# A change to a kernel

A Trainium2 kernel in raw Bass. Each change is traced through the code before it is run; then its result is given, and at the end why.

## The inputs

From the reference program:

~~~python
D_MODEL = 1024
BATCH = 1
SEQ = 256
DEPTH = 2
SSD_HEADS = 16
SSD_HEAD_DIM = 64
SSD_INNER = SSD_HEADS * SSD_HEAD_DIM
SSD_GROUPS = 2
SSD_STATE = 128
SSD_CONV = 4
SSD_CHUNK = 128
SSD_CONV_CH = SSD_INNER + 2 * SSD_GROUPS * SSD_STATE
DT_MIN = 1e-3
DT_MAX = 1e-1
SGU_WIDTH = 1024
SGU_GROUPS = 8
SGU_GROUP_DIM = SGU_WIDTH // SGU_GROUPS
SGU_CHUNK = 128
MLA_HEADS = 16
MLA_Q_RANK = 256
MLA_KV_RANK = 128
MLA_NOPE = 64
MLA_ROPE = 32
MLA_V = 64
MLA_QK = MLA_NOPE + MLA_ROPE
MLA_WIDTH = MLA_HEADS * MLA_V
ATTN_BLOCK = 128
ROPE_BASE = 10000.0
N_BRANCH = 3
IN_SSD = 2 * SSD_INNER + 2 * SSD_GROUPS * SSD_STATE + SSD_HEADS
IN_SGU = 2 * SGU_WIDTH
IN_MLA = MLA_Q_RANK + MLA_KV_RANK + MLA_ROPE
IN_GATE = N_BRANCH * D_MODEL
N_IN = IN_SSD + IN_SGU + IN_MLA + IN_GATE
FFN_DENSE = 2816
N_EXPERTS = 8
TOP_K = 2
FFN_EXPERT = 3584
N_DENSE = (DEPTH + 1) // 2
N_MOE = DEPTH // 2
EPS = 1e-6
LN_EPS = 1e-5
kernel_name = 'hybrid_ssd_sgu_mla_moe_block'
~~~

The reference program's inputs, by name, type and shape:

~~~text
x: float32 [1, 256, 1024]
mix_norm_g: float32 [2, 1024]
w_in: float32 [2, 1024, 8112]
conv_w: float32 [2, 4, 1536]
conv_b: float32 [2, 1536]
dt_bias: float32 [2, 16]
a_log: float32 [2, 16]
d_skip: float32 [2, 16]
ssd_norm_g: float32 [2, 1024]
sgu_ln_g: float32 [2, 1024]
sgu_ln_b: float32 [2, 1024]
sgu_w: float32 [2, 8, 128, 128]
sgu_b: float32 [2, 8, 128]
q_norm_g: float32 [2, 256]
w_uq: float32 [2, 256, 1536]
kv_norm_g: float32 [2, 128]
w_ukv: float32 [2, 128, 2048]
q_head_g: float32 [2, 96]
k_head_g: float32 [2, 96]
w_br_ssd: float32 [2, 1024, 1024]
w_br_sgu: float32 [2, 1024, 1024]
w_br_mla: float32 [2, 1024, 1024]
w_out: float32 [2, 1024, 1024]
ffn_norm_g: float32 [2, 1024]
ffn_w_gate: float32 [1, 1024, 2816]
ffn_w_up: float32 [1, 1024, 2816]
ffn_w_down: float32 [1, 2816, 1024]
router_w: float32 [1, 1024, 8]
moe_w_gate: float32 [1, 8, 1024, 3584]
moe_w_up: float32 [1, 8, 1024, 3584]
moe_w_down: float32 [1, 8, 3584, 1024]
~~~

## The kernel

This version passes the check below. Parts that the changes do not touch are left out, as marked.

~~~python
from contextlib import ExitStack
import concourse.bass as bass
from concourse import mybir
ALU = mybir.AluOpType
ACT = mybir.ActivationFunctionType
F32 = mybir.dt.float32
I32 = mybir.dt.int32
F32R = mybir.dt.float32r
AX = mybir.AxisListType
P = 128
NT = 2
D = 1024
KD = D // P
DEPTH = 2
HEADS = 16
HD = 64
QK = 96
NOPE = 64
# ... lines 19 to 24 left out
N = 512
SLOT = KD * N
FFN_DENSE = 2816
FFN_EXPERT = 3584
EXPERTS = 8
MAX_ITEMS = 11
ITEM_SLOTS = 16
# ... lines 32 to 47 left out
N_CONST = _at
# ... lines 49 to 79 left out
    for kind, i in attention_order():
# ... lines 81 to 93 left out
        for panel, first in CLAIMED_BEFORE.items():
# ... lines 95 to 106 left out
        elif name in TURN_BANKS:
# ... lines 108 to 141 left out
    out, waiting = {}, ()
    for kind, i in attention_order():
# ... lines 144 to 166 left out
MOE_RING = 7
DENSE_PANELS = [(c, min(N, FFN_DENSE - c)) for c in range(0, FFN_DENSE, N)]
MOE_PANELS = [(c, N) for c in range(0, FFN_EXPERT, N)]
# ... lines 170 to 173 left out
MIXER_HI_SLOTS = 4
MIXER_AHEAD = 3
HI_SLOTS = 6
AHEAD = 4
# ... lines 178 to 182 left out
    order, before_job = [], {}
    use_of = {p[0]: use for use, p in enumerate(PANELS)}
    for job in JOBS:
        name, last = job[:-1], job[-1]
# ... lines 187 to 189 left out
        elif job in EARLY_PIECES:
# ... lines 191 to 217 left out
class Split:
    def __init__(self, widths):
        n = len(widths)
        self.widths = widths
        self.order = [("gate", 0), ("up", 0)]
# ... lines 223 to 225 left out
        self.at = {x: u for u, x in enumerate(self.order)}
        self.pieces = []
        self.first = []
        for u, (kind, i) in enumerate(self.order):
# ... lines 230 to 232 left out
            self.pieces += [(u, o, step, o + step == total) for o in range(0, total, step)]
        self.first.append(len(self.pieces))
    def through(self, kind, i):
        return self.first[self.at[(kind, i)] + 1]
DENSE = Split([w for _, w in DENSE_PANELS])
# ... lines 238 to 243 stand in the diff
MOE_SLOTS = (4, 5, 6, 2, 0, 1, 3)
SLOT_FREE_AFTER = {4: "yT_mla11", 5: "yT_mla11", 6: "br_mla11", 3: "out11"}
EACH_LAYER = {
# ... lines 247 to 252 left out
    "rows_hi_made": 1, "yT_hi_made": 16, "yT_lo_made": 4, "dt_exp": 1,
    "mixer_hi_made": len(MIXER_PIECES), "mixer_lo_made": len(MIXER_PIECES),
    "mixer_piece_used": sum(what == "piece" for what, _ in USED.values())}
DENSE_ADDS = {"panel_done": len(DENSE.order), "piece_used": len(DENSE.pieces) - len(DENSE.order),
# ... lines 257 to 263 stand in the diff
    def mark(self, ins):
        self.n += 1
        ins.then_inc(self.sem, 1)
    def sync(self):
        self.eng.wait_ge(self.sem, self.n)
    def link(self, ins):
        self.mark(ins)
        self.sync()
def hybrid_trunk(nc, A, out):
    with ExitStack() as ctx:
        def sb(name, shape, dt=F32):
            return ctx.enter_context(nc.sbuf_tensor(name, shape, dt))
        x = sb("x", [P, NT, D])
        rows_of = sb("rows_of", [P, EXPERTS, 2], I32)
# ... lines 278 to 280 left out
        const = sb("const", [P, N_CONST])
# ... lines 282 to 287 left out
        small = sb("small", [P, 512])
# ... lines 289 to 292 left out
        item_tab = sb("item_tab", [1, ITEM_SLOTS + 1], I32)
# ... lines 294 to 296 left out
        ps = ctx.enter_context(nc.psum_tensor("ps", [P, 8, N], F32))
        fn_rows = nc.dram_tensor("fn_rows", (NT * P, D), F32, kind="Internal").ap()
        x_rows = nc.dram_tensor("x_rows", ((NT + 1) * P, D), F32, kind="Internal").ap()
# ... lines 300 to 309 left out
        at = RING * SLOT
# ... lines 311 to 313 left out
        kT, _ = piece(at, HEADS, NT * P)
        xin, at = piece(at, 2, 2, NT * P + TAPS - 1)
        xc, at = piece(at, CONV_CHUNKS, NT * P)
        qT, _ = piece(at, HEADS, NT * P)
        xh, at = piece(at, NT, D)
        tmp, _ = piece(at_conv + KD * NT * P, HEADS * QK)
        key_sq, _ = piece(at_conv + KD * NT * P, NT * HEADS * NOPE)
        xs, at = piece(at, NT, D)
        o, _ = piece(at, NT, D)
        q, at = piece(at, NT, HEADS * QK)
        at += 48
        at_k = at
        k, at = piece(at, NT, HEADS * QK)
        v, at = piece(at, NT, HEADS, HD)
        prob, _ = piece(at, 2, N)
        probT, _ = piece(at + 2 * N, 2, N)
        lat, _ = piece(at, NT, LAT_DT)
        sgu_wT, _ = piece(at, 8, P)
        mt, at = piece(at, 4, N)
        xn, _ = piece(at, NT, D)
        u, at = piece(at, NT, D)
        vs, at = piece(at, NT, D)
        sgu_raw, _ = piece(at, 8, P)
        cbm, _ = piece(at + 8 * P, 4, P)
        at_yT = at
        yT, at = piece(at, KD, NT * P)
        adt_wide, _ = piece(at_yT + 12 * P, NT, P)
        latT, _ = piece(at, 3, NT * P)
        b_tok, _ = piece(at + 3 * NT * P, 2, P)
        gate, at = piece(at, NT, N)
        prev, _ = piece(at, 2, N)
        xd, _ = piece(at + 2 * N, D)
        merged, at = piece(at, NT, D)
        at_mixer_hi = at
        assert at + MIXER_HI_SLOTS * D <= free
        at = MOE_RING * SLOT
        fn, at = piece(at, NT, D)
        at_sg = at
        sg, at = piece(at, NT, N)
        at_h = at
        h, at = piece(at, NT, N)
        at_xg = at
        xg, at = piece(at, KD, P)
        at_y = at
        rows_, at = piece(at, D)
        pick, at = piece(at, NT, P)
        wpick, at = piece(at, NT, P)
        at_place = at
        at += NT * P
        items, at = piece(at, 8, ITEM_SLOTS * EXPERTS)
        pos_item, at = piece(at, NT, ITEM_SLOTS)
        route, at = piece(at, 12, NT, EXPERTS)
        def over(name, base, at, shape):
            return nc.alloc_sbuf_tensor_at(name, [P] + shape, F32R, offset=base + 4 * at)
        w_lo = [over(f"w_lo{s}", arena_base, s * SLOT, [SLOT]) for s in range(MOE_RING)]
        w_item = items[:, 7, 0:NT * (ITEM_SLOTS + 1)].rearrange("p (t i) -> p t i", t=NT)
# ... lines 370 to 384 left out
        hid_hi = over("hid_hi", arena_base, at, [NT, N])
        hid_lo = over("hid_lo", arena_base, at + NT * N, [NT, N])
# ... lines 387 to 389 left out
        w_hi = over("w_hi", arena_base, at, [HI_SLOTS, D])
        at += HI_SLOTS * D
        found, at = piece(at, EXPERTS, 3)
        goes_to, at = piece(at, EXPERTS, 2)
# ... lines 394 to 432 left out
        found_by = slot_words[:].rearrange("p (e t c) -> p e t c", e=EXPERTS, t=NT)
# ... lines 434 to 439 left out
        ident = cst("ident", P)
        tri = cst("tri", P)
        before = cst("before", P)
# ... lines 443 to 452 left out
        def sem(name):
            return ctx.enter_context(nc.semaphore(name))
        const_in = sem("const_in")
        setup_done = sem("setup_done")
        go = sem("go")
        begun = sem("begun")
        stored = sem("stored")
        vec_in = sem("vec_in")
        vec_used = sem("vec_used")
# ... lines 462 to 468 stand in the diff
        x_back = sem("x_back")
        ring_full = [sem(f"ring_full{s}") for s in range(MOE_RING)]
        ring_used = [sem(f"ring_used{s}") for s in range(MOE_RING)]
        arrived = sem("arrived")
        numbers = [arrived.num]
        def local(name):
            s = sem(name)
            numbers.append(s.num)
            return s
        bank_full = local("bank_full")
        bank_free = [local(f"bank_free{b}") for b in range(8)]
        dve_steps = local("dve_steps")
        small_in = local("small_in")
        dt_in = local("dt_in")
        S = {name: local(name) for name in (
            "squared", "mean_made", "rooted", "normed", "conv_made", "silu_made", "dt_neg", "dt_log", "a_exp",
            "adt_made", "tail_made", "cs_exp", "xs_made", "xd_made", "decay_made", "mt_made", "y_made", "ysq_made",
# ... lines 486 to 489 left out
            "frooted", "frs_made", "fn_made", "sg_made", "h_made", "t_full", "hid_hi_made", "hid_made",
# ... lines 491 to 497 stand in the diff
        bank_uses = [sum(bank_of(name) == b for name in JOBS) for b in range(8)]
# ... lines 499 to 549 left out
        def hidden_in(i, tiles):
            return slice(0, 2) if tiles == 2 else slice(i % 2, i % 2 + 1)
        def hidden_free(eng, split, i, tiles, past, before):
            if i > 2 - tiles:
                wait_panel(eng, split, "down", i - (1 if tiles == 2 else 2), past, before)
# ... lines 555 to 570 left out
        def begin(eng, turn):
            eng.wait_ge(go, turn)
            eng.sem_inc(begun, 1)
# ... lines 574 to 587 left out
        def _(sp):
# ... lines 589 to 654 left out
            for e in range(EXPERTS):
                for u in range(len(MOE.order)):
                    s, n = moe_slot(u), u // MOE_RING
                    if e == 0 and n == 0 and s in SLOT_FREE_AFTER:
                        sp.wait_ge(bank_full, (DEPTH - 1) * len(JOBS) + JOB[SLOT_FREE_AFTER[s]] + 1)
                    sp.wait_ge(ring_used[s], e * ITEM_USES + uses0[s] + n + 1)
                    moe_panel(u, slice(e, e + 1))
            sp.wait_ge(routed, 1)
            n_items = sp.value_load(item_tab[0:1, ITEM_SLOTS:ITEM_SLOTS + 1], min_val=EXPERTS, max_val=MAX_ITEMS)
            with sp.Fori(STRAIGHT, n_items) as i:
                with sp.If(i < n_items - 1):
                    e2 = sp.value_load(item_tab[0:1, bass.ds(i + 1, 1)], min_val=0, max_val=EXPERTS - 1)
                    for u in range(len(MOE.order)):
# ... lines 668 to 679 stand in the diff
            pool.memset(xin[:, :, :, 0:TAPS - 1], 0.0).then_inc(setup_done, 1)
            pool.memset(ones, 1.0).then_inc(setup_done, 1)
            pool.memset(small[:], 0.0).then_inc(setup_done, 1)
            pool.wait_ge(setup_done, 4)
# ... lines 684 to 689 stand in the diff
            pool.wait_ge(S["fn_made"], 2)
            pool.dma_start(fn_rows.rearrange("(t p) d -> p t d", p=P), fn).then_inc(rows_stored, 16)
            pool.dma_start(x_rows[0:NT * P].rearrange("(t p) d -> p t d", p=P), x[:]).then_inc(rows_stored, 16)
            pool.dma_start(x_rows[NT * P:], x[:, 0, :]).then_inc(rows_stored, 16)
            pool.wait_ge(rows_stored, 48)
            for e in range(STRAIGHT):
                if e:
                    pool.wait_ge(S["slots_made"], e)
                    pool.wait_ge(S["y_hi_made"], 2 * e)
                    pool.indirect_dma_start(x_rows, bass.IndirectOffsetOnAxis(ap=rows_of[:, e - 1, 1:2], axis=0), rows_, None,
                                            compute_op=ALU.add).then_inc(rows_added, 16)
                pool.wait_ge(S["slots_made"], e + 2)
                pool.wait_ge(S["gathered"], 2 * e + 2)
                if e:
# ... lines 704 to 716 stand in the diff
        @block.tensor
        def _(pe):
            turn = [0]
            unreleased = []
# ... lines 721 to 734 left out
            def release():
                while unreleased:
                    s, signal, n = unreleased.pop(0)
                    pe.wait_ge(signal, n)
                    pe.sem_inc(ring_used[s], 1)
# ... lines 740 to 749 left out
            def both(a_hi, a_lo):
# ... lines 751 to 757 stand in the diff
                def turn_hidden(i):
                    pe.wait_ge(S["h_made"], before["h_made"] + hidden_past + i + 1)
                    for t in range(tiles):
# ... lines 761 to 769 stand in the diff
                        pe.wait_ge(S["hid_made"], before["hid_made"] + hidden_past + i)
                    if kind == "down" and at_ == 0:
                        pe.wait_ge(S["hid_made"], before["hid_made"] + hidden_past + i + 1)
                    if before["lo_made"] + pieces_past + c >= 0:
                        pe.wait_ge(S["lo_made"], before["lo_made"] + pieces_past + c + 1)
                    hi, lo = w_hi[:, c % HI_SLOTS, 0:n], w_lo[s][:, at_:at_ + n]
                    for t in range(tiles):
                        if kind == "down":
                            j = at_ // D
                            a_hi, a_lo = (a[:, hidden_in(i, tiles), :][:, t, j * P:(j + 1) * P] for a in (hid_hi, hid_lo))
                            for half in range(2):
                                cs_ = slice(half * N, (half + 1) * N)
# ... lines 782 to 1110 left out
            E8 = EXPERTS
            pe.matmul(ps[:, 1, 0:E8], before, chosen[:, 0, :], start=True, stop=True)
            pe.matmul(ps[:, 1, E8:2 * E8], before, chosen[:, 1, :], start=True, stop=False)
            pe.matmul(ps[:, 1, E8:2 * E8], ones, chosen[:, 0, :], start=False, stop=True).then_inc(S["ranks"], 1)
            pe.matmul(ps[:, 4, 0:E8], ones, chosen[:, 0, :], start=True, stop=False)
            pe.matmul(ps[:, 4, 0:E8], ones, chosen[:, 1, :], start=False, stop=True).then_inc(S["totals"], 1)
            stay_awake(3, w_hi[:, 0, :], 5)
            def gather(picks):
                pe.wait_ge(S["picked"], picks)
                for c in range(KD):
                    for t in range(NT):
                        last = pe.matmul(ps[:, 6 + c // 4, c % 4 * P:(c % 4 + 1) * P], fn[:, t, c * P:(c + 1) * P],
# ... lines 1123 to 1135 stand in the diff
                              start=False, stop=True).then_inc(S["scattered"], 1)
            def turn_weights(weights):
                pe.wait_ge(S["w_picked"], weights)
                for t in range(NT):
                    last = pe.transpose(ps[:, 3, t * P:(t + 1) * P], wpick[:, t, :], ident)
                last.then_inc(S["wpickT_full"], 1)
            def find_rows(e):
                pe.wait_ge(S["table_made"], 1)
                pe.wait_ge(S["picked"], e + 1)
                if e:
                    pe.wait_ge(S["slots_made"], e)
# ... lines 1147 to 1154 stand in the diff
                        last.then_inc(S["gathered"], 1)
            def straight_block(e):
                def in_panels(c):
                    if e == 0 and c == 1:
                        pe.wait_ge(S["xg_lo_made"], 2)
                    if e == 0 and c == MOE.first[MOE.at[("gate", 2)]]:
# ... lines 1161 to 1186 stand in the diff
            for e in range(STRAIGHT):
                pe.wait_ge(S["xg_lo_made"], e + 2 if e else 1)
# ... lines 1189 to 1205 stand in the diff
                give(name, act.activation(out_ap, in_ap, ACT.Copy))
            def lead(hi, s, at_, n):
                act.activation(hi, slots[s][:, at_:at_ + n], ACT.Copy).then_inc(S["hi_made"], 1)
            def ffn(split, tiles, slot_of, wait_full, before, at_end=None, early=0, past=0, scale=None):
                made = [early]
                hidden_past = past * len(split.widths)
                def full(c, u, first):
                    if first:
                        wait_full(u)
                    hi_free(act, split, c, past, before)
                def ahead(upto):
                    split_pieces(act, split, made, upto, slot_of, lead, full)
                for i, width in enumerate(split.widths):
                    ahead(split.through("gate", i) + AHEAD)
                    wait_panel(act, split, "gate", i, past, before)
                    if hidden_past + i:
                        act.wait_ge(S["h_made"], before["h_made"] + hidden_past + i)
                    if scale is None:
                        ins = act.activation(sg[:, 0:tiles, 0:width], ps[:, 0:tiles, 0:width], ACT.Silu)
                    else:
                        for t in range(tiles):
                            ins = act.activation(sg[:, t, 0:width], ps[:, t, 0:width], ACT.Silu, scale=scale[:, t:t + 1])
                    ins.then_inc(S["sg_made"], 1)
                    ahead(turned_before(split, i, tiles) + AHEAD)
                    act.wait_ge(S["t_full"], before["t_full"] + hidden_past + i + 1)
                    hidden_free(act, split, i, tiles, past, before)
                    act.activation(hid_hi[:, hidden_in(i, tiles), 0:width], ps[:, 2:2 + tiles, 0:width], ACT.Copy
                                   ).then_inc(S["hid_hi_made"], 1)
                ahead(len(split.pieces))
                if at_end:
                    at_end()
# ... lines 1237 to 1471 left out
            def lead_first(c):
                u, at_, n, _ = MOE.pieces[c]
# ... lines 1474 to 1487 left out
            for t in range(NT):
                act.activation(fn[:, t, :], x[:, t, :], ACT.Copy, scale=frs[:, t:t + 1]).then_inc(S["fn_made"], 1)
# ... lines 1490 to 1502 stand in the diff
                act.wait_ge(S["xg_made"], hh + 1)
                act.activation(xg_hi[:, 4 * hh:4 * hh + 4, :], xg[:, 4 * hh:4 * hh + 4, :], ACT.Copy
# ... lines 1505 to 1530 stand in the diff
                begin(act, item)
                def more_full(u):
                    s = moe_slot(u)
# ... lines 1534 to 1550 stand in the diff
            mark, link, sync = chain.mark, chain.link, chain.sync
# ... lines 1552 to 1559 stand in the diff
            def ffn(split, tiles, slot_of, before, after=None, tokens=None, early=0, past=0, scale=None, first_ahead=AHEAD):
# ... lines 1561 to 1567 stand in the diff
                    ahead(split.through("up", i) + (AHEAD if i else first_ahead))
                    dve.wait_ge(S["sg_made"], before["sg_made"] + hidden_past + i + 1)
                    wait_panel(dve, split, "up", i, past, before)
                    if hidden_past + i:
                        dve.wait_ge(S["t_full"], before["t_full"] + hidden_past + i)
                    if scale is None:
                        ins = dve.tensor_tensor(h[:, 0:tiles, 0:width], ps[:, 2:2 + tiles, 0:width], sg[:, 0:tiles, 0:width],
                                                ALU.mult)
                    else:
                        for t in range(tiles):
                            ins = dve.scalar_tensor_tensor(h[:, t, 0:width], ps[:, 2 + t, 0:width], scale[:, t:t + 1],
                                                           sg[:, t, 0:width], ALU.mult, ALU.mult)
                    ins.then_inc(S["h_made"], 1)
                    if tokens and i == len(split.widths) - 1:
                        tokens()
                    ahead(turned_before(split, i, tiles) + AHEAD)
                    hidden_free(dve, split, i, tiles, past, before)
                    dve.wait_ge(S["hid_hi_made"], before["hid_hi_made"] + hidden_past + i + 1)
                    dve.tensor_tensor(hid_lo[:, hidden_in(i, tiles), 0:width], ps[:, 2:2 + tiles, 0:width],
                                      hid_hi[:, hidden_in(i, tiles), 0:width].bitcast(F32), ALU.subtract).then_inc(S["hid_made"], 1)
                    if i == len(split.widths) - 1:
                        ahead(len(split.pieces))
                    if after:
                        after(i)
# ... lines 1592 to 1996 left out
            dve.tensor_tensor(r_w, r_w, spread(col("ffn", 0, KD), EXPERTS), ALU.mult)
# ... lines 1998 to 2005 left out
            def r(n):
                return route[:, n]
# ... lines 2008 to 2029 left out
            for t in range(NT):
                ins = dve.tensor_scalar(pick[:, t, :], slot_no, r(7)[:, t, 0:1], chosen[:, t, 0:1], ALU.is_equal, ALU.mult)
            ins.then_inc(S["picked"], 1)
            total = r(11)[:, 0, :]
            dve.wait_ge(S["totals"], 1)
# ... lines 2035 to 2042 left out
            def places_of(e):
                return [r(0)[:, t, e:e + 1] for t in range(NT)]
            def weights_of(e):
# ... lines 2046 to 2052 stand in the diff
                    ins = dve.tensor_scalar(pick[:, t, :], slot_no, pos[t], None, ALU.is_equal)
                ins.then_inc(S["picked"], 1)
            def place_tokens(pos):
                for t in range(NT):
                    ins = dve.tensor_scalar(wpick[:, t, :], slot_no, pos[t], None, ALU.is_equal)
                ins.then_inc(S["w_picked"], 1)
            def take_tokens(gathered):
                for hh in range(2):
                    dve.wait_ge(S["gathered"], gathered + hh + 1)
                    dve.tensor_tensor(xg[:, 4 * hh:4 * hh + 4, :], by(ps[:, 6 + hh], h=P), spread(col("ffn", 4 * hh, 4), P),
                                      ALU.mult).then_inc(S["xg_made"], 1)
            def rest_of_tokens(hi_made):
                dve.wait_ge(S["xg_hi_made"], hi_made)
                dve.tensor_tensor(xg_lo[:], xg, xg_hi[:].bitcast(F32), ALU.subtract).then_inc(S["xg_lo_made"], 1)
            def rest_of_y(hi_made):
                for half in range(2):
# ... lines 2069 to 2082 stand in the diff
            def rank_second_blocks():
                link(dve.tensor_scalar(big, total, float(P), None, ALU.is_gt))
                link(dve.tensor_scalar(rank, cst("expert", E8), 0.0, float(E8), ALU.mult, ALU.add))
                for e in range(1, E8):
                    link(dve.tensor_tensor(rank[:, e:E8], rank[:, e:E8], big[:, e - 1:e].to_broadcast([P, E8 - e]), ALU.add))
                number = by(cst("item", ITEM_SLOTS * E8), h=E8)
                link(dve.tensor_tensor(grid[0], number, repeat(rank, ITEM_SLOTS), ALU.is_equal))
                link(dve.tensor_tensor(grid[0], grid[0], repeat(big, ITEM_SLOTS), ALU.mult))
            def second_block_tokens(t):
                link(dve.tensor_tensor(grid[2], grid[0], repeat(r(0)[:, t, :], ITEM_SLOTS), ALU.mult))
# ... lines 2093 to 2101 stand in the diff
                link(dve.tensor_reduce(expert_of, grid[1], AX.X, ALU.add))
                link(dve.tensor_reduce(items[:, 6, 0:1], big, AX.X, ALU.add))
                link(dve.tensor_scalar(items[:, 6, 0:1], items[:, 6, 0:1], float(EXPERTS), None, ALU.add))
                link(dve.tensor_copy(item_tab[0:1, 0:ITEM_SLOTS], expert_of[0:1, :]))
                dve.tensor_copy(item_tab[0:1, ITEM_SLOTS:ITEM_SLOTS + 1], items[0:1, 6, 0:1]).then_inc(routed, 1)
            def weigh_tokens():
# ... lines 2108 to 2110 left out
                dve.tensor_copy(small[:, 509:510], small[:, 510:511]).then_inc(S["table_made"], 1)
            def take_rows(e):
                spare = own_token[:, NT:NT + 1]
                dve.wait_ge(S["indexed"], e + 1)
                link(dve.tensor_copy(found[:, e, :], ps[:, 3, 0:3]))
                mark(dve.tensor_copy(goes_to[:, e, 0:1], found[:, e, 0:1]))
                link(dve.scalar_tensor_tensor(goes_to[:, e, 1:2], found[:, e, 2:3], spare, found[:, e, 0:1],
# ... lines 2118 to 2123 stand in the diff
                dve.tensor_tensor(xg_lo[:, 4 * hh:4 * hh + 4, :], xg[:, 4 * hh:4 * hh + 4, :],
                                  xg_hi[:, 4 * hh:4 * hh + 4, :].bitcast(F32), ALU.subtract).then_inc(S["xg_lo_made"], 1)
# ... lines 2126 to 2138 left out
            for e in range(STRAIGHT):
                def after(i):
                    if i == 0 and e == 0:
                        weigh_tokens()
                    if i == 2:
                        if e == 0:
                            take_rows(0)
# ... lines 2146 to 2153 stand in the diff
                        second_block_tokens(e - 1)
                    if i == 2 and e == 3:
                        list_second_blocks()
                    if i == len(MOE_PANELS) - 1:
# ... lines 2158 to 2166 stand in the diff
            n_items = dve.value_load(item_tab[0:1, ITEM_SLOTS:ITEM_SLOTS + 1], min_val=EXPERTS, max_val=MAX_ITEMS)
# ... lines 2168 to 2192 stand in the diff
        "moe_w_gate", "moe_w_up", "moe_w_down"]
# ... lines 2194 to 2225 left out
~~~

## The check

Each version is built for the chip and then run in the instruction-level simulator with its race detector on. The run must end, and the outputs must be finite and agree with the reference within bounds. A version can fail by a data race, a semaphore race, a deadlock, NaN or inf, wrong values, a read of memory that it has not written, or a refusal by the build. The simulator fills memory that was never written with NaN and refuses most reads of bytes that still belong to an earlier tile. The race detector takes semaphore waits and drains, with what follows from them, as order. Queue order serves between TensorE's matmuls and transposes, except in the row-tile case below; on another engine it does not order a compute instruction's write after an earlier compute instruction's read, whatever the distance. It also counts as data races, when nothing orders them, two engines on one PSUM bank and 32-partition quadrant, reads included; two matmuls from different row tiles of one tiling mode into one bank and quadrant; and two Pool instructions in which different Q7 cores both read or both write the same 16 partitions, the cores being counted from each operand's start partition. A wait on an engine's compute instruction covers its earlier compute instructions. Most reads of SBUF or PSUM bytes last written under another tensor's name are refused, padding included.

## Change 1, to the kernel above

~~~diff
--- before.py
+++ after.py
@@ -238,6 +238,7 @@
 MOE = Split([w for _, w in MOE_PANELS])
 EARLY = 4
 STRAIGHT = EXPERTS - 1
+EARLY_RESTS = 2
 BLOCKS_MORE = MAX_ITEMS - EXPERTS
 assert len(MOE.pieces) % HI_SLOTS == 0 and EARLY <= MOE.first[1]
 SCATTER_BANKS = (6, 7, 1, 3)
@@ -257,7 +258,7 @@
               "hi_made": len(DENSE.pieces), "lo_made": len(DENSE.pieces)}
 DENSE_ADDS.update({name: len(DENSE.widths) for name in ("sg_made", "h_made", "t_full", "hid_hi_made", "hid_made")})
 NOTHING = dict.fromkeys(DENSE_ADDS, 0)
-CLEARED = dict(NOTHING, hi_made=-EARLY, lo_made=-EARLY)
+CLEARED = dict(NOTHING, hi_made=-EARLY, lo_made=-EARLY_RESTS)
 class Chain:
     def __init__(self, eng, sem):
         self.eng, self.sem, self.n = eng, sem, 0
@@ -462,7 +463,7 @@
         x_made = sem("x_made")
         zeros_made = sem("zeros_made")
         routed = sem("routed")
-        finished = sem("finished")
+        last_rows = sem("last_rows")
         rows_stored = sem("rows_stored")
         rows_in = sem("rows_in")
         rows_added = sem("rows_added")
@@ -491,7 +492,7 @@
             "mixer_hi_made", "mixer_lo_made", "mixer_piece_used", "h_hi_made", "h_lo_made",
             "yT_hi_made", "yT_lo_made", "hi_made", "lo_made", "piece_used", "panel_done", "hT_hi_made", "hT_lo_made",
             "first_tile_made", "mean_inverted", "second_normed", "picked", "w_picked", "y_hi_made", "gathered", "xg_made", "xg_hi_made", "xg_lo_made", "wpickT_full", "wpickT_made",
-            "y_copied", "scattered", "added", "dt_exp", "table_made", "indexed", "slots_made", "totals",
+            "y_copied", "half_done", "found_made", "scattered", "added", "dt_exp", "table_made", "indexed", "slots_made", "totals",
             "logits", "chosen", "ranks", "gap_made", "gap_exp")}
         assert numbers == list(range(numbers[0], numbers[0] + len(numbers)))
         cleared = range(numbers[0], numbers[-1] + 1)
@@ -668,12 +669,6 @@
                         s, n = moe_slot(u), u // MOE_RING
                         sp.wait_ge(ring_used[s], (i + 1) * ITEM_USES + (uses0[s] + n + 1))
                         moe_panel(u, bass.ds(e2, 1))
-            for half in range(2):
-                for t in range(NT):
-                    sp.wait_ge(finished, 2 * half + t + 1)
-                    cs_ = slice(half * N, (half + 1) * N)
-                    sp.dma_start(out[0, t * P:(t + 1) * P, cs_], x[:, t, cs_]).then_inc(stored, 16)
-            sp.wait_ge(stored, 64)
         @block.gpsimd
         def _(pool):
             pool.memset(vec[:], 0.0).then_inc(setup_done, 1)
@@ -684,6 +679,8 @@
             for s in range(MOE_RING):
                 pool.sem_inc(ring_used[s], 1)
             pool.sem_inc(vec_used, 1)
+            for _ in range(STRAIGHT):
+                pool.sem_inc(stored, 64)
             for L in range(1, DEPTH):
                 pool.wait_ge(x_made, 4 * L)
                 pool.memset(xin[:, :, :, 0:TAPS - 1], 0.0).then_inc(zeros_made, 1)
@@ -704,13 +701,20 @@
                     pool.wait_ge(rows_added, 16 * e)
                 pool.indirect_dma_start(rows_, None, fn_rows, bass.IndirectOffsetOnAxis(ap=rows_of[:, e + 1, 0:1], axis=0)
                                         ).then_inc(rows_in, 16)
-            pool.dma_start(x[:], x_rows[0:NT * P].rearrange("(t p) d -> p t d", p=P)).then_inc(x_back, 16)
             pool.wait_ge(routed, 1)
             n_items = pool.value_load(item_tab[0:1, ITEM_SLOTS:ITEM_SLOTS + 1], min_val=EXPERTS, max_val=MAX_ITEMS)
             pool.wait_ge(arrived, 3)
             pool.sem_clear(cleared)
             pool.sem_inc(go, STRAIGHT)
+            pool.wait_ge(last_rows, 2)
+            pool.indirect_dma_start(x_rows, bass.IndirectOffsetOnAxis(ap=rows_of[:, STRAIGHT - 1, 1:2], axis=0), rows_, None,
+                                    compute_op=ALU.add).then_inc(rows_added, 16)
+            pool.wait_ge(rows_added, 16 * STRAIGHT)
+            pool.dma_start(x[:], x_rows[0:NT * P].rearrange("(t p) d -> p t d", p=P)).then_inc(x_back, 16)
             with pool.Fori(STRAIGHT, n_items):
+                pool.wait_ge(S["slots_made"], 1)
+                pool.indirect_dma_start(rows_, None, fn_rows, bass.IndirectOffsetOnAxis(ap=rows_of[:, STRAIGHT, 0:1], axis=0)
+                                        ).then_inc(rows_in, 16)
                 pool.wait_ge(arrived, 3)
                 pool.sem_clear(cleared)
                 pool.sem_inc(go, 1)
@@ -751,7 +755,7 @@
                 return lambda kk, t: (a_hi[:, kk, t * P:(t + 1) * P], a_lo[:, kk, t * P:(t + 1) * P])
             hsplit, ssplit, ysplit = both(hT_hi, hT_lo), both(ssd_hi, yT_lo), both(yT_hi, yT_lo)
             def ffn(split, tiles, slot_of, lhs, acc, before, before_turn=None, before_down=None, past=0, in_first=None,
-                    turn_late=True):
+                    turn_late=True, by_halves=False):
                 n_panels = len(split.widths)
                 panels_past, pieces_past = past * len(split.order), past * len(split.pieces)
                 hidden_past = past * n_panels
@@ -761,9 +765,34 @@
                         for j in range(split.widths[i] // P):
                             last = pe.transpose(ps[:, 2 + t, j * P:(j + 1) * P], h[:, t, j * P:(j + 1) * P], ident)
                     last.then_inc(S["t_full"], 1)
+                def last_down_by_halves(c, u):
+                    s, i = slot_of(u), n_panels - 1
+                    a_hi, a_lo = (a[:, hidden_in(i, tiles), :][:, 0] for a in (hid_hi, hid_lo))
+                    pe.wait_ge(S["hid_made"], before["hid_made"] + hidden_past + i + 1)
+                    for half in range(2):
+                        cs_ = slice(half * N, (half + 1) * N)
+                        for j in range(4):
+                            if half == 0:
+                                pe.wait_ge(S["lo_made"], before["lo_made"] + pieces_past + c + j + 1)
+                            hi, lo = w_hi[:, (c + j) % HI_SLOTS, :], w_lo[s][:, j * D:(j + 1) * D]
+                            own = slice(j * P, (j + 1) * P)
+                            pe.matmul(acc(0, half), a_hi[:, own], hi[:, cs_], start=False, stop=False)
+                            pe.matmul(acc(0, half), a_hi[:, own], lo[:, cs_], start=False, stop=False)
+                            last = pe.matmul(acc(0, half), a_lo[:, own], hi[:, cs_], start=False, stop=(j == 3))
+                            if half == 1:
+                                last.then_inc(S["panel_done" if j == 3 else "piece_used"], 1)
+                            elif j == 3:
+                                last.then_inc(S["half_done"], 1)
+                            if half == 0 and j == 0:
+                                release()
+                    unreleased.append((s, S["panel_done"], before["panel_done"] + panels_past + u + 1))
                 for c, (u, at_, n, ends) in enumerate(split.pieces):
                     kind, i = split.order[u]
                     s, width = slot_of(u), split.widths[i]
+                    if by_halves and kind == "down" and i == n_panels - 1:
+                        if at_ == 0:
+                            last_down_by_halves(c, u)
+                        continue
                     if turn_late and kind == "gate" and i == 1 and at_ == 0:
                         pe.wait_ge(S["sg_made"], before["sg_made"] + hidden_past + 1)
                     if kind == "up" and i and at_ == 0:
@@ -1123,13 +1152,12 @@
                                          pick[:, t, :], start=(t == 0), stop=(t == NT - 1))
                     if c % 4 == 3:
                         last.then_inc(S["gathered"], 1)
-            def scatter(copied, placed):
-                if placed:
-                    pe.wait_ge(S["wpickT_made"], placed)
+            def scatter():
+                pe.wait_ge(S["wpickT_made"], 1)
                 for j in range(4):
                     half, t = j // 2, j % 2
                     if t == 0:
-                        pe.wait_ge(S["y_copied"], copied - 1 + half)
+                        pe.wait_ge(S["y_copied"], 1 + half)
                     pe.matmul(ps[:, SCATTER_BANKS[j]], place_T[:, t, :], y_hi[:, half * N:(half + 1) * N],
                               start=True, stop=False)
                     pe.matmul(ps[:, SCATTER_BANKS[j]], place_T[:, t, :], y_lo[half][:],
@@ -1147,8 +1175,13 @@
                 for t in range(NT):
                     last = pe.matmul(ps[:, 3, 0:3], pick[:, t, :], found_by[:, e, t, :], start=(t == 0), stop=(t == NT - 1))
                 last.then_inc(S["indexed"], 1)
+            def find_more_rows():
+                pe.wait_ge(S["picked"], 1)
+                for t in range(NT):
+                    last = pe.matmul(ps[:, 3, 0:3], pick[:, t, :], found_by[:, 0, t, :], start=(t == 0), stop=(t == NT - 1))
+                last.then_inc(S["indexed"], 1)
             def turn_rows(e):
-                pe.wait_ge(rows_in, 16 * e)
+                pe.wait_ge(rows_in, e * 16 + 16)
                 for c in range(KD):
                     last = pe.transpose(ps[:, 6 + c // 4, c % 4 * P:(c % 4 + 1) * P], rows_[:, c * P:(c + 1) * P], ident)
                     if c % 4 == 3:
@@ -1161,26 +1194,30 @@
                         find_rows(0)
                     if c == MOE.first[MOE.at[("gate", 4)]]:
                         find_rows(e + 1)
+                    if e == STRAIGHT - 1 and c == MOE.first[MOE.at[("down", 4)]]:
+                        pe.wait_ge(routed, 1)
+                        items_in.append(pe.value_load(item_tab[0:1, ITEM_SLOTS:ITEM_SLOTS + 1], min_val=EXPERTS,
+                                                      max_val=MAX_ITEMS))
                 def before_turn():
                     if e:
                         pe.wait_ge(S["y_hi_made"], 2 * e)
                 def before_down():
-                    turn_rows(e + 1)
-                    if e == STRAIGHT - 1:
-                        turn_weights(1)
+                    turn_rows(e)
                 ffn(MOE, 1, moe_slot, lambda kk, t: (xg_hi[:, kk, :], xg_lo[:, kk, :]), lambda t, half: ps[:, 4 + half],
                     DENSE_ADDS, before_turn, before_down, e, in_panels)
-            def expert_block(past, before, copied, placed, added, picks, weights, in_first=None):
+            items_in = []
+            def expert_block(item):
+                def in_panels(c):
+                    if c == MOE.first[MOE.at[("gate", 4)]]:
+                        find_more_rows()
                 def before_turn():
-                    if copied:
-                        scatter(copied, placed)
+                    pe.wait_ge(last_rows, 2)
                 def before_down():
-                    if added:
-                        pe.wait_ge(S["added"], added)
-                    gather(picks)
-                    turn_weights(weights)
+                    turn_rows(item)
+                    turn_weights(1)
                 ffn(MOE, 1, moe_slot, lambda kk, t: (xg_hi[:, kk, :], xg_lo[:, kk, :]), lambda t, half: ps[:, 4 + half],
-                    before, before_turn, before_down, past, in_first, turn_late=not copied)
+                    CLEARED, before_turn, before_down, 0, in_panels, by_halves=True)
+                scatter()
             pe.wait_ge(S["fn_made"], 2)
             gather(1)
             stay_awake(5, w_hi[:, 0, :], 5)
@@ -1189,17 +1226,11 @@
                 straight_block(e)
             release()
             pe.sem_inc(arrived, 1)
-            pe.wait_ge(routed, 1)
-            n_items = pe.value_load(item_tab[0:1, ITEM_SLOTS:ITEM_SLOTS + 1], min_val=EXPERTS, max_val=MAX_ITEMS)
-            with pe.Fori(STRAIGHT, n_items) as item:
-                for _ in range(4):
-                    pe.matmul(ps[:, 0, 0:2 * P], ident, const[:, 0:2 * P], start=True, stop=True)
+            with pe.Fori(STRAIGHT, items_in[0]) as item:
                 begin(pe, item)
-                expert_block(0, CLEARED, 2, 0, 2, 1, 1)
+                expert_block(item)
                 release()
                 pe.sem_inc(arrived, 1)
-            begin(pe, n_items)
-            scatter(2, 0)
         @block.scalar
         def _(act):
             def copy_out(name, out_ap, in_ap):
@@ -1490,13 +1521,15 @@
             def lead_tokens(made):
                 act.wait_ge(S["xg_made"], made)
                 act.activation(xg_hi[:], xg, ACT.Copy).then_inc(S["xg_hi_made"], 1)
-            def place(turned, scattered):
-                act.wait_ge(S["wpickT_full"], turned)
-                if scattered:
-                    act.wait_ge(S["scattered"], scattered)
+            def place():
+                act.wait_ge(S["wpickT_full"], 1)
                 act.activation(place_T[:], by(ps[:, 3, 0:NT * P], h=P), ACT.Copy).then_inc(S["wpickT_made"], 1)
             def copy_y():
                 for half in range(2):
+                    if half == 0:
+                        act.wait_ge(S["half_done"], 1)
+                    else:
+                        act.wait_ge(S["panel_done"], len(MOE.order))
                     act.activation(y_hi[:, half * N:(half + 1) * N], ps[:, 4 + half], ACT.Copy
                                    ).then_inc(S["y_hi_made"], 1)
             for hh in range(2):
@@ -1505,26 +1538,28 @@
                                ).then_inc(S["xg_hi_made"], 1)
             act.wait_ge(S["gap_made"], 1)
             act.activation(route[:, 4, :, 0:1], route[:, 3, :, 0:1], ACT.Exp).then_inc(S["gap_exp"], 1)
+            def weigh_rows(e, signal):
+                for half in range(2):
+                    act.activation(rows_[:, half * N:(half + 1) * N], ps[:, 4 + half], ACT.Copy, scale=found[:, e, 1:2]
+                                   ).then_inc(signal, 1)
             for e in range(STRAIGHT):
                 def moe_full(u):
                     s = moe_slot(u)
                     act.wait_ge(ring_full[s], 16 * (e * ITEM_USES + uses0[s] + u // MOE_RING + 1))
                 def at_end():
                     lead_tokens(2 * e + 4)
-                    if e == STRAIGHT - 1:
-                        place(1, 0)
                 if e:
                     act.wait_ge(S["panel_done"], DENSE_ADDS["panel_done"] + e * len(MOE.order))
                     act.wait_ge(S["slots_made"], e)
-                    for half in range(2):
-                        act.activation(rows_[:, half * N:(half + 1) * N], ps[:, 4 + half], ACT.Copy, scale=found[:, e - 1, 1:2]
-                                       ).then_inc(S["y_hi_made"], 1)
+                    weigh_rows(e - 1, S["y_hi_made"])
                 ffn(MOE, 1, moe_slot, moe_full, DENSE_ADDS, at_end, EARLY, e)
                 act.wait_ge(ring_full[first], 16 * ((e + 1) * ITEM_USES + uses0[first] + 1))
                 lead_early(e + 1, DENSE_ADDS)
-            act.wait_ge(S["wpickT_made"], 1)
             act.wait_ge(S["panel_done"], DENSE_ADDS["panel_done"] + STRAIGHT * len(MOE.order))
+            act.wait_ge(S["slots_made"], STRAIGHT)
+            act.wait_ge(S["hi_made"], DENSE_ADDS["hi_made"] + STRAIGHT * len(MOE.pieces) + EARLY)
             act.sem_inc(arrived, 1)
+            weigh_rows(STRAIGHT - 1, last_rows)
             act.wait_ge(routed, 1)
             n_items = act.value_load(item_tab[0:1, ITEM_SLOTS:ITEM_SLOTS + 1], min_val=EXPERTS, max_val=MAX_ITEMS)
             with act.Fori(STRAIGHT, n_items) as item:
@@ -1534,17 +1569,22 @@
                     act.wait_ge(ring_full[s], item * (16 * ITEM_USES) + 16 * (uses0[s] + u // MOE_RING + 1))
                 def more_end():
                     lead_tokens(2)
-                    place(1, 4)
-                copy_y()
+                    place()
                 ffn(MOE, 1, moe_slot, more_full, NOTHING, more_end, EARLY)
                 with act.If(item < n_items - 1):
                     act.wait_ge(ring_full[first], item * (16 * ITEM_USES) + 16 * (uses0[first] + 1 + ITEM_USES))
                     lead_early(1, NOTHING)
-                act.wait_ge(S["wpickT_made"], 1)
-                act.wait_ge(S["panel_done"], len(MOE.order))
+                    act.wait_ge(S["hi_made"], len(MOE.pieces))
+                copy_y()
+                act.wait_ge(stored, item * 64)
+                for j in range(4):
+                    half, t = j // 2, j % 2
+                    act.wait_ge(S["added"], j + 1)
+                    cs_ = slice(half * N, (half + 1) * N)
+                    act.dma_start(out[0, t * P:(t + 1) * P, cs_], x[:, t, cs_]).then_inc(stored, 16)
                 act.sem_inc(arrived, 1)
-            begin(act, n_items)
-            copy_y()
+            act.wait_ge(stored, n_items * 64)
+            act.activation(small[:, 511:512], small[:, 511:512], ACT.Copy)
         @block.vector
         def _(dve):
             chain = Chain(dve, dve_steps)
@@ -1552,8 +1592,8 @@
             def rest(hi, s, at_, n):
                 dve.tensor_tensor(w_lo[s][:, at_:at_ + n], slots[s][:, at_:at_ + n], hi.bitcast(F32), ALU.subtract
                                   ).then_inc(S["lo_made"], 1)
-            def rest_early(past, before):
-                for c in range(EARLY):
+            def rest_early(past, before, pieces=EARLY):
+                for c in range(pieces):
                     u, at_, n, _ = MOE.pieces[c]
                     dve.wait_ge(S["hi_made"], before["hi_made"] + past * len(MOE.pieces) + c + 1)
                     rest(w_hi[:, c, 0:n], moe_slot(u), at_, n)
@@ -1561,7 +1601,8 @@
                 made = [early]
                 hidden_past, pieces_past = past * len(split.widths), past * len(split.pieces)
                 def led(c, u, first):
-                    dve.wait_ge(S["hi_made"], before["hi_made"] + pieces_past + c + 1)
+                    if before["hi_made"] + pieces_past + c >= 0:
+                        dve.wait_ge(S["hi_made"], before["hi_made"] + pieces_past + c + 1)
                 def ahead(upto):
                     split_pieces(dve, split, made, upto, slot_of, rest, led)
                 for i, width in enumerate(split.widths):
@@ -2046,7 +2087,7 @@
                 return [r(9)[:, t, e:e + 1] for t in range(NT)]
             def more_places_of(item):
                 return [pos_item[:, t, bass.ds(item, 1)] for t in range(NT)]
-            def weights_before(item):
+            def more_weights_of(item):
                 return [w_item[:, t, bass.ds(item, 1)] for t in range(NT)]
             def pick_tokens(pos):
                 for t in range(NT):
@@ -2069,14 +2110,13 @@
                     dve.wait_ge(S["y_hi_made"], hi_made + half + 1)
                     dve.tensor_tensor(y_lo[half][:], ps[:, 4 + half], y_hi[:, half * N:(half + 1) * N].bitcast(F32),
                                       ALU.subtract).then_inc(S["y_copied"], 1)
-            def add_outputs(signal, scattered, weight, halves_signal=(1,)):
+            def add_outputs(weight):
                 for j in range(4):
                     half, t = j // 2, j % 2
-                    dve.wait_ge(S["scattered"], scattered + j + 1)
+                    dve.wait_ge(S["scattered"], j + 1)
                     cut = x[:, t, half * N:(half + 1) * N]
-                    ins = dve.scalar_tensor_tensor(cut, ps[:, SCATTER_BANKS[j]], weight[t], cut, ALU.mult, ALU.add)
-                    if half in halves_signal:
-                        ins.then_inc(signal, 1)
+                    dve.scalar_tensor_tensor(cut, ps[:, SCATTER_BANKS[j]], weight[t], cut, ALU.mult, ALU.add
+                                             ).then_inc(S["added"], 1)
             big, rank = items[:, 5, 0:E8], items[:, 5, E8:2 * E8]
             grid = [by(items[:, n, :], h=E8) for n in range(4)]
             expert_of = items[:, 4, 0:ITEM_SLOTS]
@@ -2093,9 +2133,9 @@
                 link(dve.tensor_reduce(pos_item[:, t, :], grid[2], AX.X, ALU.add))
                 link(dve.tensor_scalar(pos_item[:, t, :], pos_item[:, t, :], -float(P), None, ALU.add))
                 link(dve.tensor_tensor(grid[3], grid[0], repeat(r(9)[:, t, :], ITEM_SLOTS), ALU.mult))
-                link(dve.tensor_reduce(w_item[:, t, 1:], grid[3], AX.X, ALU.add))
+                link(dve.tensor_reduce(w_item[:, t, 0:ITEM_SLOTS], grid[3], AX.X, ALU.add))
                 link(dve.tensor_copy(pos_item[:, t, STRAIGHT:E8], r(0)[:, t, STRAIGHT:E8]))
-                link(dve.tensor_copy(w_item[:, t, STRAIGHT:E8 + 1], r(9)[:, t, STRAIGHT - 1:E8]))
+                link(dve.tensor_copy(w_item[:, t, STRAIGHT:E8], r(9)[:, t, STRAIGHT:E8]))
             def list_second_blocks():
                 which = by(cst("expert", ITEM_SLOTS * E8), h=E8)
                 link(dve.tensor_tensor(grid[1], grid[0], which, ALU.mult))
@@ -2118,6 +2158,11 @@
                                               ALU.mult, ALU.subtract))
                 link(dve.tensor_scalar(goes_to[:, e, 1:2], goes_to[:, e, 1:2], -1.0, spare, ALU.mult, ALU.add))
                 dve.tensor_copy(rows_of[:, e, :], goes_to[:, e, :]).then_inc(S["slots_made"], 1)
+            def take_more_rows():
+                dve.wait_ge(S["indexed"], 1)
+                dve.tensor_copy(goes_to[:, STRAIGHT, 0:1], ps[:, 3, 0:1]).then_inc(S["found_made"], 1)
+                dve.wait_ge(S["found_made"], 1)
+                dve.tensor_copy(rows_of[:, STRAIGHT, 0:1], goes_to[:, STRAIGHT, 0:1]).then_inc(S["slots_made"], 1)
             take_tokens(0)
             for hh in range(2):
                 dve.wait_ge(S["xg_hi_made"], hh + 1)
@@ -2146,8 +2191,6 @@
                         pick_tokens(places_of(e + 1))
                     if i == 4:
                         take_rows(e + 1)
-                        if e == STRAIGHT - 1:
-                            place_tokens(places_of(e))
                     if i == 5 and e == 0:
                         rank_second_blocks()
                     if i == 2 and e in (1, 2):
@@ -2158,9 +2201,9 @@
                         rest_of_tokens(e + 3)
                 ffn(MOE, 1, moe_slot, DENSE_ADDS, after, lambda: take_tokens(2 * e + 2), EARLY, e,
                     first_ahead=AHEAD if e else 1)
-                rest_early(e + 1, DENSE_ADDS)
+                rest_early(e + 1, DENSE_ADDS, EARLY if e < STRAIGHT - 1 else EARLY_RESTS)
             dve.wait_ge(S["xg_lo_made"], EXPERTS + 1)
-            dve.wait_ge(S["lo_made"], DENSE_ADDS["lo_made"] + STRAIGHT * len(MOE.pieces) + EARLY)
+            dve.wait_ge(S["lo_made"], DENSE_ADDS["lo_made"] + STRAIGHT * len(MOE.pieces) + EARLY_RESTS)
             dve.wait_ge(S["panel_done"], DENSE_ADDS["panel_done"] + STRAIGHT * len(MOE.order))
             dve.sem_inc(arrived, 1)
             dve.wait_ge(routed, 1)
@@ -2168,25 +2211,24 @@
             with dve.Fori(STRAIGHT, n_items) as item:
                 begin(dve, item)
                 def after_more(i):
-                    if i == 0:
-                        dve.wait_ge(x_back, 16)
-                        add_outputs(S["added"], 0, weights_before(item))
-                    if i == len(MOE_PANELS) - 3:
+                    if i == 2:
                         pick_tokens(more_places_of(item + 1))
+                    if i == 4:
+                        take_more_rows()
                         place_tokens(more_places_of(item))
                     if i == len(MOE_PANELS) - 1:
                         rest_of_tokens(1)
-                rest_of_y(0)
-                ffn(MOE, 1, moe_slot, CLEARED, after_more, lambda: take_tokens(0), EARLY)
+                ffn(MOE, 1, moe_slot, CLEARED, after_more, lambda: take_tokens(0), EARLY_RESTS)
                 with dve.If(item < n_items - 1):
-                    rest_early(1, CLEARED)
+                    rest_early(1, CLEARED, EARLY_RESTS)
                     dve.wait_ge(S["lo_made"], len(MOE.pieces))
                 dve.wait_ge(S["xg_lo_made"], 1)
-                dve.wait_ge(S["panel_done"], len(MOE.order))
+                rest_of_y(0)
+                dve.wait_ge(x_back, 16)
+                dve.wait_ge(stored, item * 64)
+                add_outputs(more_weights_of(item))
+                dve.wait_ge(S["added"], 4)
                 dve.sem_inc(arrived, 1)
-            begin(dve, n_items)
-            rest_of_y(0)
-            add_outputs(finished, 0, weights_before(n_items), (0, 1))
 _INS = ["x", "mix_norm_g", "w_in", "conv_w", "conv_b", "dt_bias", "a_log", "d_skip", "ssd_norm_g", "sgu_ln_g",
         "sgu_ln_b", "sgu_w", "sgu_b", "q_norm_g", "w_uq", "kv_norm_g", "w_ukv", "q_head_g", "k_head_g", "w_br_ssd",
         "w_br_sgu", "w_br_mla", "w_out", "ffn_norm_g", "ffn_w_gate", "ffn_w_up", "ffn_w_down", "router_w",
~~~

### Trace

1. Hunks in order.
- `EARLY_RESTS = 2`; `CLEARED` has `lo_made=-2` and keeps `hi_made=-4`.
- `finished` is replaced by `last_rows`, outside the cleared range; `half_done` and `found_made` join `S`.
- SP loses the output stores.
- Pool adds 7 x 64 to `stored`. After the first clear it scatter-adds block 6 and reads x back; each item it gathers into `rows_`.
- PE gets `last_down_by_halves` (banks 4, 5), `find_more_rows` (bank 3), `turn_rows(item)` (banks 6, 7) and `scatter` at the item's end (banks 6, 7, 1, 3).
- ACT gets `weigh_rows`, `copy_y` at the item's end, and output DMAs counted on `stored`.
- DVE rests two early pieces, shifts `w_item`, adds `take_more_rows`, and adds outputs at the item's end.

2. Do the early piece counts agree? With L = `len(MOE.pieces)`, ACT makes 4 + 7(L-4) + 28 = 7L+4 after the dense part, as its new wait says. DVE makes 4 + 7(L-4) + 24 + 2 = 7L+2, equal to `STRAIGHT * len(MOE.pieces) + EARLY_RESTS`. After the clear DVE starts at c=2: `hi_made` -4+2 and -4+3 are negative, so there is no wait; c=4 waits 1. Pieces 2 and 3 of `w_hi` were finished before ACT's `arrived`, which orders them through `go`. PE skips the wait for c=0, 1 and waits 1 for c=2, which is DVE's first increment.

3. Item 7 with a successor: ACT makes L-4 pieces, then four early ones, and waits `hi_made` L. DVE's `rest_early(1, CLEARED, 2)` waits L-3 and L-2, and `lo_made` ends at (L-2)+2 = L. On the last item both branches are skipped; there `y_hi_made`, waited on by DVE, covers ACT's earlier increments, and `added` 4 covers DVE's.

4. Can `last_down_by_halves` starve ACT or DVE? It gives no `piece_used` in half 0 while it waits for four `lo_made`. The last down has width 512, hence four pieces, L-4 to L-1. `w_hi` has six slots, so these need pieces L-10 to L-7, all used earlier. ACT's early pieces of the next item reuse pieces L-6 to L-3; half 1 releases L-4 and L-3 without needing ACT. The total is three `piece_used` plus one `panel_done`, as before. `continue` skips only the last down's pieces. The ordinary path already waits for `hid_made` i+1 at that panel's first piece, so turning the last hidden tile must come before it; its call and that of `before_down` are in lines left out.

5. Is `copy_y` safe on PSUM? Half 0 waits `half_done` 1, attached to the last matmul into bank 4; PE then writes bank 5. Half 1 waits for all panels. DVE reads bank 4 after `y_hi_made` 1 while ACT may read bank 5. These are different banks. The PSUM page of the Trainium skill makes same-bank reads a collision too; none meet here.

6. Block 6: ACT waits all its panels and `slots_made` 7, which is `take_rows(6)`. Then it signals `arrived` and runs `weigh_rows(6, last_rows)` from banks 4 and 5. Could the first down of item 7 overwrite them? `before_turn` waits `last_rows` 2, the place where the straight blocks wait `y_hi_made` for the same purpose. `rows_` was read by the transposes of `turn_rows(6)`, covered by `panel_done`; the scatter of block 5 completed before the gather that PE waited for. `last_rows` is not cleared, so increments after `arrived` are harmless. Pool waits 2, adds, waits `16 * STRAIGHT` = 112, and only then loads x. The DMA page of the Trainium skill calls for the completion wait between such accesses; it is there.

7. `rows_in`: straight `turn_rows(e)` waits 16(e+1), from 16 to 112, matching gathers of experts 1 to 7. Item 7 waits 128, the eighth gather. Item 8 waits 144; item 10 waits 176. Each gather is issued after `slots_made` 1 in its own item and PE waits for its completion, so increments cannot mix.

8. New row lookup: DVE picks at i=2, PE matches at gate 4, DVE takes at i=4. That is the straight order, so no cycle. `pick` holds `more_places_of(item + 1)`; at item 10 the index is 11 of 16, whose place is -128, giving token 0, a valid gather. Only column 0 of the result is used; that it is the token number follows from `goes_to[:, e, 0:1]`. The making of `found_by` is left out, including whether column 0 agrees for every expert; a token number has no reason to differ. `found_made` orders the write and read of `goes_to`. The previous gather reading `rows_of[:, 7]` was complete before PE's `gathered`, which DVE waited for.

9. Bank 3: `take_more_rows` reads it, then `place_tokens` signals `w_picked`; `turn_weights` waits for that. ACT's `place` waits `wpickT_full`, and `scatter` waits `wpickT_made`. Banks 6 and 7: `y_copied` comes after DVE's `take_tokens` reads. With one tile the gate uses bank 0, so bank 1 is free.

10. Does end-of-item work form a cycle? DVE waits for two next-item early pieces before `rest_of_y`, and PE waits for `y_copied` before its final release. The next panel 0 reuses the slot of panel 14, already released; panel 20's late release does not hold it. ACT can lead, DVE can rest, and scatter follows.

11. Output: `stored` starts at 448 = 7*64. Item 7 passes; its four DMAs make 512, the wait of item 8. With 11 items the final wait is 704. Each DMA waits `added` j+1, and DVE does not change x again before `stored`. DVE's own `added` 4 wait orders its read-modify-write across items. The first add waits `x_back` 16, after the block 6 scatter.

12. Weights: `w_item[:, t, 7]` now holds `r(9)` of expert 7 and index 8 onward the second blocks, the same indexing as `pos_item`. The unshifted reduction width is 16, and both slices 7:8 have one element.

13. Clears: PE's releases wait `panel_done`; `scattered` is waited by DVE; `slots_made` is waited by Pool; ACT's `wpickT_made` is waited by PE. All precede three arrivals. The removed final turn is balanced: every engine's last wait is for item n_items-1.

14. Aliases: lines 370-384, which place `y_hi` and `y_lo`, are left out. If `y_hi` lies over `rows_`, `half_done` follows the transposes and the next gather follows `arrived`, so it is safe. An overlay on `xg` would meet DVE's `rest_of_tokens`, but no printed line shows one. `items_in[0]` needs the callback to run at a down piece, and that call too is left out. The total number of semaphores, up by two, cannot be formed.

15. No printed line yields a fault. The riskiest new access is the reuse of banks 4 and 5 around `weigh_rows`, closed by `pe.wait_ge(last_rows, 2)`; next is x between items, closed by `dve.wait_ge(stored, item * 64)`. The forecast is a pass, with remaining doubt in the unseen overlays and the callback.

Verdict before the run: it passes the check (chance of passing: 80 in 100).

### Result

The version passed the check. It also gave the right result on a Trainium2 chip.

## Why change 1 passed

A near version failed with a semaphore race:

~~~text
SemaphoreRace: Pool (I-19309) drains, which waits for semaphore $141  to reach 16, the software DGE's count for the DMAs it queued on it, but the semaphore is at 0 after being decremented or cleared by Pool (I-930) without a dma_reset: on hardware Pool is still waiting (dma_reset the semaphore before clearing it).
~~~

From that version to this one:

~~~diff
--- before.py
+++ after.py
@@ -481,5 +481,4 @@
         dve_steps = local("dve_steps")
         small_in = local("small_in")
-        more_in = local("more_in")
         dt_in = local("dt_in")
         S = {name: local(name) for name in (
@@ -716,5 +715,5 @@
                 pool.wait_ge(S["slots_made"], 1)
                 pool.indirect_dma_start(rows_, None, fn_rows, bass.IndirectOffsetOnAxis(ap=rows_of[:, STRAIGHT, 0:1], axis=0)
-                                        ).then_inc(more_in, 16)
+                                        ).then_inc(rows_in, 16)
                 pool.wait_ge(arrived, 3)
                 pool.sem_clear(cleared)
@@ -1182,6 +1181,6 @@
                     last = pe.matmul(ps[:, 3, 0:3], pick[:, t, :], found_by[:, 0, t, :], start=(t == 0), stop=(t == NT - 1))
                 last.then_inc(S["indexed"], 1)
-            def turn_rows(arrives, n):
-                pe.wait_ge(arrives, n)
+            def turn_rows(e):
+                pe.wait_ge(rows_in, e * 16 + 16)
                 for c in range(KD):
                     last = pe.transpose(ps[:, 6 + c // 4, c % 4 * P:(c % 4 + 1) * P], rows_[:, c * P:(c + 1) * P], ident)
@@ -1204,9 +1203,9 @@
                         pe.wait_ge(S["y_hi_made"], 2 * e)
                 def before_down():
-                    turn_rows(rows_in, 16 * e + 16)
+                    turn_rows(e)
                 ffn(MOE, 1, moe_slot, lambda kk, t: (xg_hi[:, kk, :], xg_lo[:, kk, :]), lambda t, half: ps[:, 4 + half],
                     DENSE_ADDS, before_turn, before_down, e, in_panels)
             items_in = []
-            def expert_block():
+            def expert_block(item):
                 def in_panels(c):
                     if c == MOE.first[MOE.at[("gate", 4)]]:
@@ -1215,5 +1214,5 @@
                     pe.wait_ge(last_rows, 2)
                 def before_down():
-                    turn_rows(more_in, 16)
+                    turn_rows(item)
                     turn_weights(1)
                 ffn(MOE, 1, moe_slot, lambda kk, t: (xg_hi[:, kk, :], xg_lo[:, kk, :]), lambda t, half: ps[:, 4 + half],
@@ -1230,5 +1229,5 @@
             with pe.Fori(STRAIGHT, items_in[0]) as item:
                 begin(pe, item)
-                expert_block()
+                expert_block(item)
                 release()
                 pe.sem_inc(arrived, 1)
~~~

The easiest place to break is the semaphore of Pool's gather, which now runs in a loop where Pool also executes `pool.sem_clear(cleared)`. The passing version signals the gather with `.then_inc(rows_in, 16)`. `rows_in = sem("rows_in")` is not made by `local`, so its number is not in `numbers`, and the clear leaves it alone. The count simply grows: seven straight gathers make 112, and `pe.wait_ge(rows_in, e * 16 + 16)` waits 128 for item 7 and at most 176 for item 10.

The near version declared `more_in = local("more_in")`, inside the cleared range, and waited for 16 in every item. Likely semaphore $141 is `more_in` and I-930 is the `sem_clear`; the message does not name them. It says that Pool's drain still expects the software DGE's count of 16 while the semaphore stands at 0, cleared without a `dma_reset`. PE's wait for the data does not help, since the rule concerns the queue's own record of the count.

That rule decides the case and comes from the message. The Trainium skill's DMA page says to dedicate a semaphore that is 0 at first DMA use and to wait for multiples of 16. The message says that hardware would still be waiting; the near version on a chip: not run.

The trace in hindsight. The forecast was right. Step 7 came nearest: its waits of 128, 144 and 176 recount correctly and presuppose a semaphore that survives the clear. It never states that `rows_in` lies outside `cleared`, and step 13 goes through the clears without the Pool gather's semaphore, so the real risk was closed only in part.

Steps 4, 8 and 14 rested partly on left-out lines: where the callbacks are called, how `found_by` is made, the overlays of `y_hi` and `y_lo`, and the semaphore total. The result settles that none of these breaks this version, in the simulator or in the chip run.

To carry over. When a change moves a Pool-issued DMA into a loop that clears semaphores, check that its completion semaphore lies outside the cleared range and that its waits count on across the iterations; the message names a `dma_reset` before the clear as what a cleared one needs.
